# A change to a kernel

A Trainium2 kernel in Tile. Each change is traced through the code before it is run; then its result is given, and at the end why.

## The inputs

From the reference program:

~~~python
D_MODEL = 1024
BATCH = 1
SEQ = 512
DEPTH = 2
CHUNK = 64
Q_BLOCK = 128
PLE_DIM = 256
MLA_HEADS = 4
MLA_NOPE = 64
MLA_ROPE = 32
MLA_V = 64
MLA_Q_RANK = 192
MLA_KV_RANK = 128
ROPE_THETA = 10000.0
DIFF_HEADS = 4
DIFF_QK = 64
DIFF_V = 2 * DIFF_QK
SB_HEADS = 4
SB_D = 64
REL_BUCKETS = 32
REL_MAX_DIST = 128
N_EXPERTS = 16
N_GROUPS = 4
EXPERTS_PER_GROUP = N_EXPERTS // N_GROUPS
TOP_K = 2
D_EXPERT = 512
MLA_IN = MLA_Q_RANK + MLA_KV_RANK + MLA_ROPE
DIFF_IN = 2 * DIFF_HEADS * 2 * DIFF_QK + DIFF_HEADS * DIFF_V
SB_IN = 3 * SB_HEADS * SB_D
D_IN = MLA_IN + DIFF_IN + SB_IN
D_MIX = MLA_HEADS * MLA_V + DIFF_HEADS * DIFF_V + SB_HEADS * SB_D
DEEPNORM_ALPHA = (2 * DEPTH) ** 0.25
DEEPNORM_BETA = (8 * DEPTH) ** -0.25
EPS = 1e-5
NEG_INF = -1e30
kernel_name = "hybrid_chunk_causal_mla_diff_stickbreak_moe"
~~~

The reference program's inputs, by name, type and shape:

~~~text
x: float32 [1, 512, 1024]
p: float32 [2, 1, 512, 256]
positions: int32 [1, 512]
w_in: float32 [2, 1024, 2656]
mla_q_norm: float32 [2, 192]
mla_w_uq: float32 [2, 192, 384]
mla_kv_norm: float32 [2, 128]
mla_w_ukv: float32 [2, 128, 512]
diff_lambda_q1: float32 [2, 64]
diff_lambda_k1: float32 [2, 64]
diff_lambda_q2: float32 [2, 64]
diff_lambda_k2: float32 [2, 64]
diff_subln: float32 [2, 128]
rel_bias: float32 [32, 4]
w_o: float32 [2, 1024, 1024]
ln1_g: float32 [2, 1024]
ln1_b: float32 [2, 1024]
router_w: float32 [1024, 16]
router_b: float32 [16]
w_gate: float32 [2, 16, 1024, 512]
w_up: float32 [2, 16, 1024, 512]
w_down: float32 [2, 16, 512, 1024]
ple_proj: float32 [2, 256, 1024]
ple_gate: float32 [2, 1024, 1024]
ln2_g: float32 [2, 1024]
ln2_b: float32 [2, 1024]
~~~

## The kernel

This version passes the check below. Parts that the changes do not touch are left out, as marked.

~~~python
import math
from contextlib import ExitStack
from fractions import Fraction
import concourse.bass as bass
import concourse.tile as tile
from concourse import mybir
from concourse._compat import with_exitstack
F32 = mybir.dt.float32
F32R = mybir.dt.float32r
BF = mybir.dt.bfloat16
I32 = mybir.dt.int32
U32 = mybir.dt.uint32
AF = mybir.ActivationFunctionType
OP = mybir.AluOpType
# ... lines 15 to 17 left out
L, S, D, NT = 2, 512, 1024, 4
NE, DE = 16, 512
ALPHA = (2 * L) ** 0.25
LINE = 640
CAP = 112
# ... lines 23 to 34 left out
def constants():
# ... lines 36 to 51 left out
    for x in range(LINE):
        rel = x - 511
        onehot[[b for t, b in STEPS if t is None or rel >= t][-1], x] = 1.0
# ... lines 55 to 67 left out
def tile_kernel(ctx, tc, A, out):
    nc = tc.nc
    V, SC, PE, G = nc.vector, nc.scalar, nc.tensor, nc.gpsimd
    f32 = lambda ap: ap.bitcast(F32)
    one = ctx.enter_context(tc.tile_pool(name="one", bufs=1))
    w2 = ctx.enter_context(tc.tile_pool(name="w2", bufs=5))
    w4 = ctx.enter_context(tc.tile_pool(name="w4", bufs=4))
    sm = ctx.enter_context(tc.tile_pool(name="sm", bufs=4))
    ps = ctx.enter_context(tc.tile_pool(name="ps", bufs=2, space=bass.MemoryType.PSUM))
    dr = ctx.enter_context(tc.tile_pool(name="dr", bufs=1, space=bass.MemoryType.DRAM))
    FLEX = (10, 13)
    MRING = [(4, 6), (14, 15), (5, 7)]
    TEMP = 11
    LAST = 8
    TPOS = 3
    SLOTS = [i for i in range(15) if i not in (*FLEX, TEMP, LAST)]
    RA = one.tile([128, len(SLOTS), 2048], F32R, name="RA")
    NRAW = 3
    RAW = one.tile([128, NRAW, 2048], F32, name="RAW")
    VB = one.tile([128, 4096], F32, name="VB")
    CT = one.tile([128, C_KEEP], F32, name="CT")
    IDB = one.tile([128, 128], BF, name="IDB")
    STB = one.tile([128, 128], BF, name="STB")
    CHB = one.tile([128, 64], BF, name="CHB")
    IOB = one.tile([128, 128], BF, name="IOB")
    TRB = one.tile([128, 128], BF, name="TRB")
    ONB = one.tile([128, 128], BF, name="ONB")
# ... lines 95 to 100 stand in the diff
    lnp = ctx.enter_context(tc.tile_pool(name="lnp", bufs=1))
    RW = one.tile([128, 8, 32], F32R, name="RW")
    RB = one.tile([128, 16], F32, name="RB")
    ID = CT[:, C_ID:C_ID + 128]
    col = lambda k: CT[:, k:k + 1]
    bias_d = dr.tile([4, 128, 1280], F32, name="bias_d")
    row_d = dr.tile([4, LINE], F32, name="row_d")
    line_d = dr.tile([4, 128, LINE], F32, name="line_d")
    tab_d = dr.tile([3, 16, 512], F32, name="tab_d")
# ... lines 110 to 116 stand in the diff
    def trp():
        return ps.tile([128, 4, 128], F32, tag="tr", name="trp")
    def after(later, earlier, wait=mybir.DependencyClass.NoSync):
        for e in earlier:
            tc.add_manual_dep(later.ins, e.ins.name, mybir.DependencyInfo(wait, mybir.DependencyReason.DATA),
                              reason="order")
    def hint(label):
        E = mybir.EngineType
        tc.mark_branch_hint_location(label, "LikelyTaken", engines=[E.PE, E.DVE, E.Activation, E.Pool, E.SP])
    def R(slot, off, n, k=None):
        ap = (RA[:, SLOTS.index(slot)] if slot in SLOTS else state[f"slot{slot}"])[:, off:off + n]
        return ap.rearrange("p (k n) -> p k n", k=k) if k else ap
    def bc(src, n):
        return bass.AP(tensor=src.tensor, offset=src.offset, ap=[[0, 128], [1, n]])
    def column(src, n):
        return bass.AP(tensor=src.tensor, offset=src.offset, ap=[[1, n], [1, 1]])
    k512 = lambda t: t.rearrange("p (k c) -> p k c", c=512)
    k256 = lambda t: t.rearrange("p (k c) -> p k c", c=256)
    tsl = lambda t: slice(t * 128, (t + 1) * 128)
    def take(name, dtype, tag="LN"):
        state[name] = lnp.tile([128, 2048], dtype, name=name, tag=tag)
    state = {"ring": [0, 1, 2], "hold": [], "first": [], "copies": []}
    take("LN", F32)
    def raw_chunk(pieces, n):
        i = state["ring"].pop(0)
        state["ring"].append(i)
        t = (RAW[:, i] if i < NRAW else state[f"raw{i}"])[:, :n]
        for view, src in pieces:
            d = nc.sync.dma_start(view(t), src)
            state["last_load"] = d
            if state["hold"]:
                after(d, state["hold"], mybir.DependencyClass.Sync)
        return t
    def split(src, hi, lo, scale=None):
        if scale is None:
            return [SC.copy(hi, src), V.tensor_sub(lo, src, f32(hi))]
        return [SC.activation(hi, src, AF.Copy, scale=scale),
                V.scalar_tensor_tensor(lo, src, scale, f32(hi), op0=OP.mult, op1=OP.subtract)]
    def convert(raw, pair, n):
        hi, lo = R(pair[0], 0, n), R(pair[1], 0, n)
        for a in range(0, n, 1024):
            b = min(n, a + 1024)
            after(SC.copy(hi[:, a:b], raw[:, a:b]), state["copies"])
            after(V.tensor_sub(lo[:, a:b], raw[:, a:b], f32(hi[:, a:b])), state["first"])
        return hi, lo
    def chunk512(src, pair):
        hi, lo = convert(raw_chunk([(k512, src)], 2048), pair, 2048)
        return k512(hi), k512(lo)
    def mm3(o, sh, sl, mh, ml, start, stop):
        PE.matmul(o, sh, mh, start=start, stop=False)
        PE.matmul(o, sh, ml, start=False, stop=False)
        return PE.matmul(o, sl, mh, start=False, stop=stop)
    HS = (0, 1, 2, 3)
    def hT(part, k):
        return R(HS[2 * part + k // 4], (k % 4) * 512, 512)
    def rows_to_T(row, t, tags=("tr", "tr")):
        subs, his = [], []
        for g in range(2):
            p = acc(tags[g]).rearrange("p (j n) -> p j n", j=4)
            for j in range(4):
                PE.transpose(p[:, j], row[:, tsl(4 * g + j)], ID)
            hi, lo = [R(HS[2 * i + g], 0, 2048, 4)[:, :, tsl(t)] for i in range(2)]
            done = split(p, hi, lo)
            subs.append(done[1])
            his.append(done[0])
        return subs, his
    def base(t, a=0, b=1024):
        return VB[:, t * 1024 + a:t * 1024 + b]
    VD = VB[:, :2048].rearrange("p (t n) -> p t n", t=4)
    VS = VB[:, 2048:3072].rearrange("p (t n) -> p t n", t=4)
    VM = RAW[:, 2, 1024:].rearrange("p (t n) -> p t n", t=4)
    SC.dma_start(CT, A["consts"][:, :C_KEEP])
    masks = w4.tile([128, C_ALL - C_KEEP], F32, name="masks", tag="w4")
    SC.dma_start(masks, A["consts"][:, C_KEEP:])
    pos = A["positions"]
    place = lambda t: base((t + 2) % NT)
    loads = []
    for t in range(NT):
        if t == 1:
            first_raw = raw_chunk([(k256, A["w_in"][0].rearrange("(k p) c -> p k c", p=128)[:, :, 2400:2656])], 2048)
            loads.append(state["last_load"])
        d = nc.sync.dma_start(place(t), A["x"][0, tsl(t), :])
        after(d, loads[-1:] if t else [])
# ... lines 200 to 210 left out
    W_IN = [A["w_in"][l].rearrange("(k p) c -> p k c", p=128) for l in range(L)]
    def first_chunks(l):
        raw = first_raw if l == 0 else raw_chunk([(k256, W_IN[l][:, :, 2400:2656])], 2048)
        hi, lo = convert(raw, (5, 7), 2048)
        return k256(hi), k256(lo)
    def value_chunks(l):
        return [chunk512(W_IN[l][:, 4 * i:4 * i + 4, 1376:1888], ((4, 6), (5, 7))[i]) for i in range(2)]
    def layer_params(l):
        q = G if l == 0 else nc.sync
# ... lines 220 to 226 left out
        lv = w2.tile([128, 4, 64], F32, name="lv", tag="w2")
# ... lines 228 to 231 left out
        V.tensor_reduce(le, lv[:, 0:4:2], axis=AX.X, op=OP.add)
        return gq, le
    first = first_chunks(0)
    MAGIC = 1.5 * 2.0 ** 23
    def nearest(o, x, unit):
        V.tensor_scalar(o, x, MAGIC * unit, None, op0=OP.add)
        V.tensor_scalar(o, o, -MAGIC * unit, None, op0=OP.add)
    def axpy(o, x, s, y):
        V.scalar_tensor_tensor(o, x, s, y, op0=OP.mult, op1=OP.add)
    def rotary_tables():
        p64 = w2.tile([128, 64], I32, name="p64", tag="w2")
        G.dma_start(p64, bass.AP(tensor=pos.tensor, offset=pos.offset, ap=[[0, 16], [64, 8], [1, 64]]))
        ag = w4.tile([128, 10, 64], F32, name="ag", tag="w4")
        ang, t0, d1, d2, r0, hh, mm_, ll, kk = (ag[:, i] for i in range(9))
        V.tensor_copy(ang, p64)
        V.tensor_scalar(ang, ang, col(K_INV), None, op0=OP.mult)
# ... lines 248 to 260 left out
        V.tensor_scalar(ll, d1, c1[2], None, op0=OP.mult)
# ... lines 262 to 276 left out
        SC.activation(cos_t, cos_t, AF.Sin, scale=-1.0, bias=halfpi)
        V.tensor_scalar(neg_t, sin_t, -1.0, None, op0=OP.mult)
        for i, t in enumerate((cos_t, neg_t, sin_t)):
            G.dma_start(tab_d[i].rearrange("f (c n) -> (f c) n", c=8), t)
    def router_weights():
        rwr = w2.tile([128, 8, 16], F32, name="rwr", tag="w2")
        G.dma_start(rwr, A["router_w"].rearrange("(k p) e -> p k e", p=128))
        split(rwr, RW[:, :, :16], RW[:, :, 16:])
        G.dma_start(RB, bc(A["router_b"], 16))
    def bias_lines():
        relb = sm.tile([32, 4], F32, name="relb", bufs=1)
        G.dma_start(relb, A["rel_bias"])
        oneh = w4.tile([32, LINE], F32, name="oneh", tag="w4")
        G.dma_start(oneh, A["onehot"])
        ln = w4.tile([4, LINE], F32, name="ln", tag="w4")
        for a, b in ((0, 512), (512, LINE)):
            p = acc()
            PE.matmul(p[:4, :b - a], relb, oneh[:, a:b], start=True, stop=True)
# ... lines 295 to 299 left out
    def position_flag():
        prow = w2.tile([1, 512], I32, name="prow", tag="w2")
        G.dma_start(prow, bass.AP(tensor=pos.tensor, offset=pos.offset, ap=[[512, 1], [1, 512]]))
        it = w2.tile([1, 512], I32, name="it", tag="w2")
        G.iota(it, pattern=[[-1, 512]], base=0, channel_multiplier=0)
        after(V.tensor_tensor(it, it, prow, op=OP.add), state["first"])
        V.tensor_tensor(it, it, prow[:, 0:1].to_broadcast([1, 512]), op=OP.bitwise_xor)
        df = w2.tile([1, 512], F32, name="df", tag="w2")
        V.tensor_scalar(df, it, 0.0, None, op0=OP.not_equal)
        mxd = sm.tile([1, 1], F32, name="mxd", bufs=1)
        V.tensor_reduce(mxd, df, axis=AX.X, op=OP.max)
# ... lines 311 to 313 left out
    def relative_bias(flag):
        for qb in range(4):
            n = 128 * (qb + 1)
            G.dma_start(bias_d[:, :, B_AT[qb]:B_AT[qb] + n].rearrange("h p n -> p h n"),
# ... lines 318 to 320 left out
        with tc.If(odd > 0):
            kf = state["LN"][:, :1024].rearrange("p (a n) -> p a n", a=2)
            rel = state["LN"][:, 1024:].rearrange("p (a n) -> p a n", a=2)
            made = w4.tile([128, 2, 512], F32, name="made", tag="w4")
            sums = [w4.tile([128, 2, 512], F32, name="sums4", tag="w4") for _ in range(2)]
# ... lines 326 to 339 left out
            for qb in range(4):
# ... lines 341 to 344 left out
                G.memset(made[:, 0, :n], 1.0)
                for i, (_, b) in enumerate(STEPS):
                    here, beyond = made[:, i % 2, :n], made[:, 1 - i % 2, :n]
                    if i + 1 < len(STEPS):
                        G.tensor_scalar(beyond, rel[:, 0, :n], float(STEPS[i + 1][0]), None, op0=OP.is_ge)
                        G.tensor_tensor(here, here, beyond, op=OP.subtract)
# ... lines 351 to 357 left out
    for l in range(L):
# ... lines 359 to 379 left out
        ring = [(4, 6), (5, 7)]
        def turn(ring=ring):
            ring.append(ring.pop(0))
            return ring[-1]
        def in_chunk(ranges, pair=None):
# ... lines 385 to 390 left out
            hi, lo = convert(raw_chunk(pieces, 8 * n), pair or turn(), 8 * n)
# ... lines 392 to 397 left out
        def proj_qk(q0, k0, qslot, kslot, ko, pair=None):
# ... lines 399 to 423 left out
        def to_PT(P, n, eng):
# ... lines 425 to 428 left out
            src = p.rearrange("p a b -> p (a b)")[:, :n]
# ... lines 430 to 434 left out
        def attend_sb(j, heads):
            av = acc("av")
# ... lines 437 to 456 left out
        def attend_diff(h, heads, pending=None):
# ... lines 458 to 461 left out
            if h % 2 == 0:
                LN = state["LN"]
                nc.sync.dma_start(LN[:, :1280], bias_d[h])
                bias = [LN[:, B_AT[qb]:B_AT[qb] + 128 * qb + 128] for qb in range(4)]
            else:
                bt = w2.tile([128, 512], F32, name="bt", tag="w2")
                LN = state["LN"]
# ... lines 469 to 495 left out
            on = w2.tile([128, 4, 128], F32, name="on", tag="w2")
# ... lines 497 to 518 left out
        def project_mla():
# ... lines 520 to 522 left out
            split(pa1, cq[0][0], cq[0][1], gq[:, 0:1])
            sq = w4.tile([128, 2, 512], F32, name="sq", tag="w4")
# ... lines 525 to 527 left out
            split(pa2, cq[1][0], cq[1][1], gq[:, 1:2])
            SC.activation(sq[:64, 1], pa2[:64], AF.Square)
            ROPE = RAW[:, 2, :1024].rearrange("p (a n) -> p a n", a=2)
# ... lines 531 to 534 left out
            kr = w4.tile([128, 2, 512], F32, name="kr", tag="w4")
# ... lines 536 to 539 left out
            split(kr[64:96, 0], MQK[0][2][64:96], MQK[0][3][64:96])
            for h in range(1, 4):
                G.dma_start(R(h, 1024, 1024)[64:96], R(0, 1024, 1024)[64:96])
            ckg = w2.tile([128, 512], F32, name="ckg", tag="w2")
            SC.activation(ckg, pb, AF.Copy, scale=gq[:, 2:3])
            sqk = w2.tile([128, 512], F32, name="sqk", tag="w2")
            SC.activation(sqk, pb, AF.Square)
            return ROPE, (sq, sqk, ckg)
        def latent_norm(sq, sqk, ckg):
            stp = acc("s")
            for t in range(NT):
                PE.matmul(stp[:, 4 + t:5 + t], sqk[:, tsl(t)], ONF[:, :1], start=True, stop=True)
            for t in range(NT):
                PE.matmul(stp[:, t:t + 1], sq[:, 0, tsl(t)], ONF[:, :1], start=True, stop=False)
                PE.matmul(stp[:, t:t + 1], sq[:64, 1, tsl(t)], ONF[:64, :1], start=False, stop=True)
            nv = sm.tile([128, 8], F32, name="nv", bufs=1)
            V.tensor_scalar(nv[:, :4], stp[:, :4], 1.0 / 192, EPS, op0=OP.mult, op1=OP.add)
            V.tensor_scalar(nv[:, 4:], stp[:, 4:8], 1.0 / 128, EPS, op0=OP.mult, op1=OP.add)
            nr = sm.tile([128, 8], F32, name="nr", bufs=1)
            G.tensor_tensor(nr, nv, HALF, op=OP.pow)
            V.tensor_scalar(rsq[:, 0], nr[:, :4], 96 ** -0.5, None, op0=OP.mult)
            V.tensor_scalar(rsq[:, 1], nr[:, :4], -(96 ** -0.5), None, op0=OP.mult)
            dg = w2.tile([128, 4, 128], F32, name="dg", tag="w2")
            for t in range(NT):
                V.tensor_scalar(dg[:, t], ID, nr[:, 4 + t:5 + t], None, op0=OP.mult)
            prb = acc("s")
            PE.matmul(prb, ONF, dg.rearrange("p t n -> p (t n)"), start=True, stop=True)
            V.tensor_tensor(ckg, ckg, prb, op=OP.mult)
            split(ckg, ck[0], ck[1])
        def up_mla(ROPE):
            uq, ukv = A["mla_w_uq"][l], A["mla_w_ukv"][l]
            raw = raw_chunk([(lambda t: t[:, 0:384], uq[0:128]), (lambda t: t[:64, 384:768], uq[128:192]),
                             (lambda t: t[64:, 384:768], uq[0:64]), (lambda t: t[:, 768:1280], ukv)], 1280)
            UN, UR, UKV = [], [], []
            for s_ in turn():
# ... lines 575 to 578 left out
            rq = raw[:, :768].rearrange("p (k h n) -> p k h n", k=2, h=4)
            for kt in range(2):
                split(rq[:, kt, :, 64:96], UR[0][:, kt], UR[1][:, kt])
                split(rq[:, kt, :, 0:64], UN[0][:, kt], UN[1][:, kt])
            rk = raw[:, 768:].rearrange("p (h s n) -> p s h n", s=2, h=4)
            for i in range(2):
                split(rk[:, i], UKV[0][:, i], UKV[1][:, i])
            p = acc()
            for kt in range(2):
                mm3(p, m2(UR[0][:, kt]), m2(UR[1][:, kt]), cq[kt][0], cq[kt][1], kt == 0, kt == 1)
            qs = RAW[:, 2, 1024:].rearrange("p (a n) -> p a n", a=2)
# ... lines 590 to 593 left out
            split(qs[:, 0], qr_hl[0], qr_hl[1])
            for h in range(4):
                G.dma_start(R(h, 0, 1024)[64:96], R(10, 1024, 1024)[32 * h:32 * h + 32])
            return UN, UKV
        def up_rest(UN, UKV):
            for j in range(2):
                p = acc()
# ... lines 601 to 603 left out
                for o in range(2):
                    split(p[64 * o:64 * o + 64], MQK[2 * j + o][0][:64], MQK[2 * j + o][1][:64])
            for j in range(2):
                p = acc()
                mm3(p, m2(UKV[0][:, 0, 2 * j:2 * j + 2]), m2(UKV[1][:, 0, 2 * j:2 * j + 2]), ck[0], ck[1], True, True)
                for o in range(2):
                    split(p[64 * o:64 * o + 64], MQK[2 * j + o][2][:64], MQK[2 * j + o][3][:64])
            for t in range(NT):
                p = acc()
                mm3(p[:, :256], ck[0][:, tsl(t)], ck[1][:, tsl(t)], m2(UKV[0][:, 1]), m2(UKV[1][:, 1]), True, True)
                SC.copy(VM[:, t], p[:, :256])
        def attend_mla(qb):
            n = 128 * (qb + 1)
            av = acc("av").rearrange("p (j n) -> p j n", j=4)
            for j in range(2):
                pts = []
                for o in range(2):
                    h = 2 * j + o
                    s = scores(*MQK[h], qb, rows=96)
                    PE.matmul(s[:, n - 64:n], IDB, CHB, start=False, stop=True)
# ... lines 624 to 627 left out
                    P = w2.tile([128, 512], F32, name="P", tag="w2")
                    z = sm.tile([128, 1], F32, name="z")
                    exps.append(SC.activation(P[:, :n], s[:, :n], AF.Exp, bias=nb, scale=rsq[:, 0, qb:qb + 1],
# ... lines 631 to 635 left out
                for kb in range(qb + 1):
                    for o in range(2):
                        PE.matmul(av[64 * o:64 * o + 64, j], VM[:, kb, (2 * j + o) * 64:(2 * j + o + 1) * 64],
                                  pts[o][:, tsl(kb)], start=kb == 0, stop=kb == qb)
            for j in range(2):
                split(av[:, j], MIX[j][0][:, tsl(qb)], MIX[j][1][:, tsl(qb)])
# ... lines 642 to 647 left out
        def zero_sums():
            if l > 0:
                return
            zero = w4.tile([128, 1024], F32, name="zero", tag="w4")
            G.memset(zero, 0.0)
            for i in range(L):
                for t in range(NT):
                    nc.sync.dma_start(y_d[i][tsl(t), :], zero)
# ... lines 656 to 663 left out
        state["copies"] = []
# ... lines 665 to 671 left out
        state["hold"], state["first"] = [], []
        lam = SC.activation(le, le, AF.Exp)
        after(lam, sig)
        V.scalar_tensor_tensor(nlam, le[:, 1:2], -lam_init, le[:, 0:1], op0=OP.add, op1=OP.subtract)
# ... lines 676 to 685 left out
        def w_o_chunk(ks, half, pair):
            pieces = [(lambda v, i=i: k512(v)[:, i:i + 2], w_o[:, ks[i]:ks[i] + 2, half * 512:(half + 1) * 512])
                      for i in (0, 2)]
            hi, lo = convert(raw_chunk(pieces, 2048), pair, 2048)
            return {k: (k512(hi)[:, i], k512(lo)[:, i]) for i, k in enumerate(ks)}
        def project_o(WO, half, t, ks, scale, total=None):
            p = acc()
            for k in ks:
                mm3(p, MIX[k][0][:, tsl(t)], MIX[k][1][:, tsl(t)], WO[k][0], WO[k][1], k == ks[0], k == ks[-1])
            b = base(t, 512 * half, 512 * half + 512)
            if total is None:
                V.scalar_tensor_tensor(b, b, scale, p, op0=OP.mult, op1=OP.add)
            else:
                V.tensor_tensor_reduce(b, p, b, scale=scale, scalar=0.0, op0=OP.add, op1=OP.add, accum_out=total)
# ... lines 700 to 702 left out
        todo = [(half, t) for half in range(2) for t in (3, 2, 0, 1)]
        def next_weights():
            WO.append(w_o_chunk(EARLY, len(WO), wop[len(WO)]))
        for c in ORDER:
            if c == "m":
                ROPE, stats = project_mla()
                wop.append(ring[-1])
                finish()
            elif c == "r":
                ups = up_mla(ROPE)
                latent_norm(*stats)
                wop.append(ring[-1])
            elif c == "u":
                up_rest(*ups)
            elif c == "E":
                next_weights()
                for t in (3, 2):
                    nc.sync.dma_start(base(t), h_src[tsl(t), :])
                for i in range(2):
                    half, t = todo.pop(0)
                    project_o(WO[half], half, t, EARLY, ALPHA)
            else:
                finish = attend_diff(int(c), dq[int(c)], finish if c == "2" else None)
        nc.sync.dma_start(state["LN"][:, :1024], bc(A["ln1_g"][l], 1024))
        nc.sync.dma_start(state["LN"][:, 1024:], bc(A["ln1_b"][l], 1024))
        next_weights()
        for t in (0, 1):
            nc.sync.dma_start(base(t), h_src[tsl(t), :])
# ... lines 731 to 735 left out
        for half, t in todo:
            project_o(WO[half], half, t, EARLY, ALPHA)
        WO = [w_o_chunk(LATE, half, ((4, 6), (10, 13))[half]) for half in range(2)]
        mring = MRING[:]
        prow_ = w4.tile([128, 4, 256], F32, name="prow_", tag="w4")
        nc.sync.dma_start(prow_, A["p"][l, 0].rearrange("(t p) d -> p t d", p=128))
        pT = [[R(12, 512 * (2 * i + kd), 512) for kd in range(2)] for i in range(2)]
        for kd in range(2):
            p = trp()
            for t in range(NT):
                PE.transpose(p[:, t], prow_[:, t, tsl(kd)], ID)
            split(p.rearrange("p a b -> p (a b)"), pT[0][kd], pT[1][kd], 0.5)
        wg = A["ple_gate"][l].rearrange("(k p) c -> p k c", p=128)
        wp = A["ple_proj"][l].rearrange("(k p) c -> p k c", p=128)
        def proj_weights(q):
            pr_ = w2.tile([128, 512], F32, name="pr_", tag="w2")
            nc.sync.dma_start(k256(pr_), wp[:, :, q * 256:(q + 1) * 256])
            pj = w4.tile([128, 2, 512], F32R, name="pj", tag="w4")
            split(pr_, pj[:, 0], pj[:, 1])
            return [k256(pj[:, i]) for i in range(2)]
# ... lines 756 to 761 stand in the diff
                mm3(p[:, :256], hT(0, k)[:, tsl(t)], hT(1, k)[:, tsl(t)], g0[0][:, k], g0[1][:, k], k == 0, k == 7)
            for kd in range(2):
                mm3(p[:, 256:], pT[0][kd][:, tsl(t)], pT[1][kd][:, tsl(t)], pj[0][:, kd], pj[1][:, kd],
                    kd == 0, kd == 1)
            th = w2.tile([128, 512], F32, name="th", tag="w2")
            SC.activation(th[:, :256], p[:, :256], AF.Tanh, scale=0.5)
            prod = V.scalar_tensor_tensor(th[:, :256], th[:, :256], 1.0, p[:, 256:], op0=OP.add, op1=OP.mult)
# ... lines 769 to 774 stand in the diff
        def first_norm(t):
            row = base(t)
            sums = sm.tile([128, 3], F32, name="sums")
            for half in range(2):
                project_o(WO[half], half, t, LATE, 1.0, sums[:, half:half + 1])
            nm = sm.tile([128, 1], F32, name="nm")
            V.tensor_scalar(nm, sums[:, 0:1], sums[:, 1:2], -1.0 / 1024, op0=OP.add, op1=OP.mult)
            sq = RAW[:, 2, :1024]
            squares[t] = SC.activation(sq, row, AF.Square, bias=nm, accum_out=sums[:, 2:3])
            z = w4.tile([128, 1024], F32, name="z", tag="w4")
            V.scalar_tensor_tensor(z, row, nm, LN[:, :1024], op0=OP.add, op1=OP.mult)
            ve = sm.tile([128, 1], F32, name="ve")
            V.tensor_scalar(ve, sums[:, 2:3], 1.0 / 1024, EPS, op0=OP.mult, op1=OP.add)
            rs = sm.tile([128, 1], F32, name="rs")
            pows[t] = G.tensor_tensor(rs, ve, HALF[:, 0:1], op=OP.pow)
            for i in range(2):
                c = slice(512 * i, 512 * i + 512)
                V.scalar_tensor_tensor(row[:, c], z[:, c], rs, LN[:, 1024 + c.start:1024 + c.stop],
                                       op0=OP.mult, op1=OP.add)
            nc.sync.dma_start(h1_d[l][tsl(t), :], row)
        def logits(t):
            for k in range(8):
                PE.matmul(plg[:, t, :32], hT(0, k)[:, tsl(t)], RW[:, k], start=k == 0, stop=False)
                PE.matmul(plg[:, t, :16], hT(1, k)[:, tsl(t)], RW[:, k, :16], start=False, stop=k == 7)
        plg = None
        for c in MLA_REST.split():
# ... lines 801 to 803 left out
            elif c[0] == "n":
                first_norm(t)
            elif c[0] == "t":
                subs, his = rows_to_T(base(t), t, tags=("tr", "av"))
            elif c[0] == "l":
                if plg is None:
                    plg = acc("av").rearrange("p (t e) -> p t e", t=4)
                logits(t)
        for e in exps:
            after(e, [lam])
        state["ring"] = [0, 1, 2]
        ew0 = gate_weights(0, (5, 7)), proj_weights(0)
# ... lines 816 to 821 left out
        SC.activation(sco, sco, AF.Exp, scale=-1.0)
        V.tensor_scalar(sco, sco, 1.0, None, op0=OP.add)
        V.reciprocal(sco, sco)
        sel = T4("sel")
        V.tensor_tensor(sel, sco, RB[:, None, :].to_broadcast([128, 4, 16]), op=OP.add)
        g4 = lambda ap: ap.rearrange("p t (g e) -> p (t g) e", g=4)
        pr = w2.tile([128, 16, 6], F32, name="pr6", tag="w2")
        e4 = g4(sel)
        V.tensor_tensor(pr[:, :, 0:3], e4[:, :, 0:3], e4[:, :, 1:4], op=OP.add)
        V.tensor_tensor(pr[:, :, 3:5], e4[:, :, 0:2], e4[:, :, 2:4], op=OP.add)
        V.tensor_tensor(pr[:, :, 5:6], e4[:, :, 0:1], e4[:, :, 3:4], op=OP.add)
# ... lines 833 to 835 left out
        V.tensor_reduce(fm, grs, axis=AX.X, op=OP.max)
# ... lines 837 to 840 left out
        V.tensor_reduce(fm, key, axis=AX.X, op=OP.max)
# ... lines 842 to 849 left out
        for t in range(NT):
            V.max(top[:, t], msk[:, t])
        for t in range(NT):
# ... lines 853 to 860 left out
        V.tensor_tensor(mb, oh[:, 0], oh[:, 1], op=OP.add)
        prk = acc("av")
        rkv = prk[:, :64].rearrange("p (t e) -> p t e", t=4)
        for t in range(NT):
            PE.matmul(rkv[:, t], TRB, mb[:, t], start=True, stop=t == 0)
            for u in range(t):
                PE.matmul(rkv[:, t], ONB, mb[:, u], start=False, stop=u == t - 1)
        for t in range(NT):
            PE.matmul(prk[:, 64:80], ONB, mb[:, t], start=t == 0, stop=t == 3)
# ... lines 870 to 876 left out
        V.tensor_reduce(rank, c8(tmp), axis=AX.X, op=OP.add)
        def slot_tables(j, name):
            pv = acc("av")
            ohs = w2.tile([128, 8, 128], BF, name="ohs", tag="w2")
            for i in range(8):
                made = V.tensor_scalar(ohs[:, i], IOB, float(CAP + 128 * (j - 1) if j else 0), rank[:, i:i + 1],
                                       op0=OP.add, op1=OP.is_equal)
                for m in range(2):
                    PE.matmul(pv[:, :16], ohs[:, i], c8(B)[:, i, 16 * m:16 * m + 16], start=i + m == 0, stop=i + m == 8)
            ti = sm.tile([128, 16], I32, name=f"ti{name}", bufs=1)
            V.tensor_scalar(ti, pv[:, :16], 1024.0, None, op0=OP.add)
            if j == 0:
                gate_parts(made)
            for i in range(8):
                PE.matmul(pv[:, 32:80], ohs[:, i], c8(B)[:, i, 32:], start=i == 0, stop=i == 7)
            vv = sm.tile([128, 48], F32, name="vv", bufs=1)
            SC.copy(vv, pv[:, 32:80])
            gs = sm.tile([128, 16], F32, name=f"gs{name}", bufs=1)
            V.tensor_add(gs, vv[:, :16], vv[:, 16:32])
            V.tensor_add(gs, gs, vv[:, 32:])
            return ti, gs, made
        def gate_parts(made):
            after(V.tensor_tensor(tmp, oh, sco[:, None].to_broadcast([128, 2, 4, 16]), op=OP.mult), [made])
            gate = sm.tile([128, 2, 4], F32, name="gate", bufs=1)
            g8 = gate.rearrange("p c t -> p (c t)")
            V.tensor_reduce(g8, c8(tmp), axis=AX.X, op=OP.add)
            den = sm.tile([128, 4], F32, name="den", bufs=1)
            V.tensor_add(den, gate[:, 0], gate[:, 1])
            V.reciprocal(den, den)
            V.tensor_tensor(gate, gate, den[:, None].to_broadcast([128, 2, 4]), op=OP.mult)
            for i in range(3):
                gb = sm.tile([128, 8], BF, name="gb", bufs=2)
                V.tensor_copy(gb, g8)
                if i < 2:
                    V.tensor_sub(g8, g8, gb)
# ... lines 912 to 919 stand in the diff
        V.tensor_copy(cmi, cmx)
        def gather(dst, idx):
            G.indirect_dma_start(out=dst, out_offset=None, in_=h1_d[l],
                                 in_offset=bass.IndirectOffsetOnAxis(ap=idx.bitcast(U32), axis=0),
                                 bounds_check=S - 1, oob_is_err=False)
        def scatter(src, idx, dst):
            G.indirect_dma_start(out=dst, out_offset=bass.IndirectOffsetOnAxis(ap=idx.bitcast(U32), axis=0),
                                 in_=src, in_offset=None, bounds_check=S - 1, oob_is_err=False, compute_op=OP.add)
# ... lines 928 to 937 stand in the diff
                for jj in range(4):
# ... lines 939 to 956 stand in the diff
                    if between and k == BETWEEN:
                        between([made])
            return p
        def overflow():
            most = nc.values_load(cmi[0:1, 0:1], min_val=0, max_val=S)
            with tc.If(most > CAP, label=f"over{l}"):
                for j in range(1, 5):
# ... lines 964 to 974 stand in the diff
                        for i in range(2):
                            ix = sm.tile([128, 1], I32, name=f"ix{i}")
                            nc.sync.dma_start(ix, ov_d[l][i, j, bass.ds(e, 1), :].rearrange("e s -> s e"))
                            idx.append(ix)
                        xg = w4.tile([128, 1024], F32, name="xg", tag="w4")
                        G.memset(xg, 0.0)
                        gather(xg, idx[0])
                        xt = w4.tile([128, 8, 128], F32, name="xt", tag="w4")
                        for g in range(2):
                            p = trp()
                            for jj in range(4):
                                PE.transpose(p[:, jj], xg[:, tsl(4 * g + jj)], ID)
                            SC.copy(xt[:, 4 * g:4 * g + 4], p)
                        pgu = []
                        for w in (wgt, wup):
                            p = acc("s")
                            for i in range(2):
                                nc.sync.dma_start(
                                    W, w[bass.ds(e, 1), :, 4 * i:4 * i + 4].rearrange("e p k c -> (e p) k c"))
                                for k in range(4):
                                    PE.matmul(p, xt[:, 4 * i + k], W[:, k], start=i + k == 0, stop=i + k == 4)
                            pgu.append(p)
                        sg = w2.tile([128, 512], F32, name="sg", tag="w2")
                        SC.activation(sg, pgu[0], AF.Silu)
                        V.tensor_tensor(sg, sg, pgu[1], op=OP.mult)
                        p = trp()
                        for kd in range(4):
                            PE.transpose(p[:, kd], sg[:, tsl(kd)], ID)
                        ht = w2.tile([128, 4, 128], F32, name="ht", tag="w2")
                        SC.copy(ht, p)
                        yt = w4.tile([128, 1024], F32, name="yt", tag="w4")
                        for half in range(2):
                            c = slice(half * 512, half * 512 + 512)
                            nc.sync.dma_start(W, wdn[bass.ds(e, 1), :, :, c].rearrange("e p k c -> (e p) k c"))
                            p = acc("s")
# ... lines 1010 to 1018 stand in the diff
            state["ring"].append(NRAW + i)
# ... lines 1020 to 1032 stand in the diff
            def turn_hidden(earlier):
                for i in range(2):
                    x = w2.tile([128, 512], F32R, name=f"ht{i}", tag="w2")[:, :4 * CAP]
                    turned.append(x.rearrange("p (k n) -> p k n", k=4))
                p = trp()
                for kd in range(4):
                    after(PE.transpose(p[:, kd, :CAP], sg[:, tsl(kd)], ID[:CAP, :CAP]), earlier)
                return split(p[:, :, :CAP], *turned)
            def ln2_weights():
                take("LN", F32)
# ... lines 1043 to 1049 stand in the diff
                    mm3(p, turned[0][:, kd], turned[1][:, kd], hi[:, kd], lo[:, kd], kd == 0, kd == 3)
                return p
# ... lines 1052 to 1073 stand in the diff
                    q = EMBEDS[e]
                    weights = gate_weights(q, turn(mring)), proj_weights(q)
# ... lines 1076 to 1082 stand in the diff
                for half in range(2):
                    p = down(half, acc("s")[:CAP])
# ... lines 1085 to 1091 stand in the diff
        LN = state["LN"]
        chain = {}
        def norm_sums(t):
# ... lines 1095 to 1103 stand in the diff
            chain["m", t] = V.tensor_scalar(nm, sums[:, 0:1], sums[:, 1:2], -1.0 / 1024, op0=OP.add, op1=OP.mult)
            SC.activation(base(t), row, AF.Square, bias=nm, accum_out=sums[:, 2:3])
            return row, sums, nm
        def norm_scale(t, row, sums, nm):
            chain["z", t] = V.scalar_tensor_tensor(row, row, nm, LN[:, :1024], op0=OP.add, op1=OP.mult)
            ve = sm.tile([128, 1], F32, name="ve")
            chain["v", t] = V.tensor_scalar(ve, sums[:, 2:3], 1.0 / 1024, EPS, op0=OP.mult, op1=OP.add)
            rs = sm.tile([128, 1], F32, name="rs")
            chain["p", t] = G.tensor_tensor(rs, ve, HALF[:, 0:1], op=OP.pow)
            return rs
        def norm_out(t, row, rs):
            if t in ON_POOL:
                for i in range(2):
                    c = slice(512 * i, 512 * i + 512)
                    SC.activation(row[:, c], row[:, c], AF.Copy, scale=rs)
                    G.tensor_tensor(row[:, c], row[:, c], LN[:, 1024 + c.start:1024 + c.stop], op=OP.add)
            else:
                chain["f", t] = V.scalar_tensor_tensor(row, row, rs, LN[:, 1024:], op0=OP.mult, op1=OP.add)
            if l + 1 < L:
                nc.sync.dma_start(h2_d[l][tsl(t), :], row)
                rows_to_T(row, t)
            else:
# ... lines 1126 to 1135 stand in the diff
                norm_out(t - 1, *at[t - 1])
        norm_out(NT - 1, *at[NT - 1])
        order = [("x", 0, 0), ("x", 0, 1), ("m", 0), ("x", 1, 0), ("x", 1, 1), ("m", 1), ("z", 0), ("v", 0),
                 ("x", 2, 0), ("x", 2, 1), ("m", 2), ("z", 1), ("v", 1), ("f", 0), ("x", 3, 0), ("x", 3, 1), ("m", 3),
                 ("z", 2), ("v", 2), ("f", 1), ("z", 3), ("v", 3), ("f", 2), ("f", 3)]
        order = [a for a in order if a in chain]
        for a, b in zip(order, order[1:]):
            after(chain[b], [chain[a]])
        state["first"] = [chain["f", 3]]
        state["hold"] = y_in
_INS = ['x', 'p', 'positions', 'w_in', 'mla_q_norm', 'mla_w_uq', 'mla_kv_norm', 'mla_w_ukv',
        'diff_lambda_q1', 'diff_lambda_k1', 'diff_lambda_q2', 'diff_lambda_k2', 'diff_subln',
        'rel_bias', 'w_o', 'ln1_g', 'ln1_b', 'router_w', 'router_b', 'w_gate', 'w_up', 'w_down',
        'ple_proj', 'ple_gate', 'ln2_g', 'ln2_b']
def kernel(**inputs):
# ... lines 1151 to 1160 left out
    res = nc.dram_tensor("out_0_dram", (1, S, D), F32, kind="ExternalOutput").ap()
# ... lines 1162 to 1165 left out
~~~

## The check

Each version is built for the chip and then run in the instruction-level simulator with its race detector on. The run must end, and the outputs must be finite and agree with the reference within bounds. A version can fail by a data race, a semaphore race, a deadlock, NaN or inf, wrong values, a read of memory that it has not written, or a refusal by the build. The simulator fills memory that was never written with NaN and refuses most reads of bytes that still belong to an earlier tile. Tile gives a tile its slot at its first write; tiles of one tag take their slots in the order in which the code first writes them, while other ready work may be reordered; a deadlock over slots is found when the kernel is built. The race detector takes semaphore waits and drains, with what follows from them, as order. Queue order serves between TensorE's matmuls and transposes, except in the row-tile case below; on another engine it does not order a compute instruction's write after an earlier compute instruction's read, whatever the distance. It also counts as data races, when nothing orders them, two engines on one PSUM bank and 32-partition quadrant, reads included; two matmuls from different row tiles of one tiling mode into one bank and quadrant; and two Pool instructions in which different Q7 cores both read or both write the same 16 partitions, the cores being counted from each operand's start partition. A wait on an engine's compute instruction covers its earlier compute instructions. Most reads of SBUF or PSUM bytes last written under another tensor's name are refused, padding included.

## Change 1, to the kernel above

~~~diff
--- before.py
+++ after.py
@@ -95,6 +95,7 @@
     ONF = one.tile([128, 128], F32, name="ONF")
     MLA_FIRST = (3, 2)
     MLA_REST = "a1 a0 n3 n2 n1 t3 l3 n0 t2 l2 t1 l1 t0 l0"
+    FETCHED = (("u", 0, 0), ("u", 0, 1), ("d", 0, 0))
     LAST_RING = [(14, 12), (5, 7), (0, 2), (1, 3), (4, 6)]
     ON_POOL = (0,)
     HALF = one.tile([128, 8], F32, name="HALF")
@@ -110,7 +111,6 @@
     h1_d = [dr.tile([S, D], F32, name=f"h1_{i}") for i in range(L)]
     h2_d = [dr.tile([S, D], F32, name=f"h2_{i}") for i in range(L)]
     ov_d = [dr.tile([2, 4, NE, 128], I32, name=f"ov_{i}") for i in range(L)]
-    over_d = dr.tile([S, D], F32, name="over_d")
     y_d = [dr.tile([S, D], F32, name=f"y_{i}") for i in range(L)]
     def acc(tag="mm"):
         return ps.tile([128, 512], F32, tag=tag, name=tag)
@@ -756,6 +756,12 @@
         def gate_weights(q, pair):
             src = wg[:, :, q * 256:(q + 1) * 256]
             return [k256(x) for x in convert(raw_chunk([(k256, src)], 2048), pair, 2048)]
+        scaled = set()
+        def scale_columns(q):
+            scaled.add(q)
+            for t in range(NT):
+                b = base(t, 256 * q, 256 * q + 256)
+                SC.activation(b, b, AF.Copy, scale=ALPHA)
         def embed(q, t, g0, pj):
             p = acc("s" if q or t < 2 else "mm")
             for k in range(8):
@@ -769,6 +775,8 @@
             if q == 0 and t >= 2:
                 after(prod, [ohs_made])
             b = base(t, 256 * q, 256 * q + 256)
+            if q in scaled:
+                return V.tensor_tensor(b, b, th[:, :256], op=OP.add)
             V.scalar_tensor_tensor(b, b, ALPHA, th[:, :256], op0=OP.mult, op1=OP.add)
         pows, squares = {}, {}
         LN = state["LN"]
@@ -912,8 +920,6 @@
                 V.tensor_tensor(c8(B)[:, :, 32 + 16 * i:48 + 16 * i], c8(oh),
                                 gb[:, :, None].to_broadcast([128, 8, 16]), op=OP.mult)
         ti, gs, ohs_made = slot_tables(0, "")
-        for t in range(NT):
-            embed(0, t, *ew0)
         cmx = sm.tile([128, 1], F32, name="cmx", bufs=1)
         V.tensor_reduce(cmx, prk[:, 64:80], axis=AX.X, op=OP.max)
         cmi = sm.tile([128, 1], I32, name="cmi", bufs=1)
@@ -928,10 +934,15 @@
         wgt = A["w_gate"][l].rearrange("e (k p) c -> e p k c", p=128)
         wup = A["w_up"][l].rearrange("e (k p) c -> e p k c", p=128)
         wdn = A["w_down"][l].rearrange("e (k p) c -> e p k c", p=128)
-        def load_tokens(e):
-            xg = w4.tile([128, 1024], F32, name="xg", tag="w4")[:CAP]
+        def fetch_tokens(e):
+            if e == 0:
+                xg = raw_chunk([], 1024)[:CAP]
+            else:
+                xg = w4.tile([128, 1024], F32, name="xg", tag="w4")[:CAP]
             G.memset(xg, 0.0)
             gather(xg, ti[:CAP, e:e + 1])
+            return xg
+        def turn_tokens(e, xg):
             xh, xl = [R(8 + e % 2, o, 8 * CAP, 8) for o in (0, 1024)]
             for g in range(2):
                 p = trp()
@@ -939,18 +950,26 @@
                     PE.transpose(p[:, jj, :CAP], xg[:, tsl(4 * g + jj)], ID[:CAP, :CAP])
                 split(p[:, :, :CAP], xh[:, 4 * g:4 * g + 4], xl[:, 4 * g:4 * g + 4])
             return xh, xl
+        fetched = {}
+        def fetch_chunk(w, e, i):
+            src = wdn[e, :, :, i * 512:(i + 1) * 512] if w == "d" else {"g": wgt, "u": wup}[w][e, :, 4 * i:4 * i + 4]
+            return raw_chunk([(k512, src)], 2048)
         def expert_chunk(w, e, i):
-            src = wdn[e, :, :, i * 512:(i + 1) * 512] if w == "d" else {"g": wgt, "u": wup}[w][e, :, 4 * i:4 * i + 4]
-            return chunk512(src, turn(mring))
-        def first_matmul(w, e, xs, between=None):
+            if (w, e, i) == ("g", 0, 0):
+                state["first"], state["copies"] = [pows[0]], [squares[0]]
+            elif (w, e, i) == ("g", 0, 1):
+                state["first"], state["copies"] = [pows[0]], [his[-1]]
+            elif (w, e, i) == ("u", 0, 1):
+                state["first"] = [ohs_made]
+            raw = fetched.pop((w, e, i), None)
+            hi, lo = convert(fetch_chunk(w, e, i) if raw is None else raw, turn(mring), 2048)
+            if e == 0:
+                state["first"], state["copies"] = [], []
+            return k512(hi), k512(lo)
+        def first_matmul(w, e, xs, between=None, chunks=None):
             p = acc(("mm", "av")[e % 2])[:CAP]
             for i in range(2):
-                if (e, w) == (0, "g"):
-                    state["first"], state["copies"] = [pows[0]], [his[-1] if i else squares[0]]
-                if (e, w, i) == (0, "u", 1):
-                    state["first"] = [ohs_made]
-                hi, lo = expert_chunk(w, e, i)
-                state["first"], state["copies"] = [], []
+                hi, lo = chunks[i] if chunks else expert_chunk(w, e, i)
                 for kk_ in range(4):
                     k = 4 * i + kk_
                     made = mm3(p, xs[0][:, k], xs[1][:, k], hi[:, kk_], lo[:, kk_], k == 0, k == 7)
@@ -964,11 +983,8 @@
                     to, go, _ = slot_tables(j, "o")
                     nc.sync.dma_start(ov_d[l][0, j - 1].rearrange("e s -> s e"), to)
                     nc.sync.dma_start(ov_d[l][1, j - 1].rearrange("e s -> s e"), go.bitcast(I32))
-                zero = w4.tile([128, 1024], F32, name="zero", tag="w4")
-                G.memset(zero, 0.0)
-                for t in range(NT):
-                    nc.sync.dma_start(over_d[tsl(t), :], zero)
-                W = RAW[:, state["ring"][0]].rearrange("p (k c) -> p k c", k=4)
+                i = state["ring"][0]
+                W = (RAW[:, i] if i < NRAW else state[f"raw{i}"]).rearrange("p (k c) -> p k c", k=4)
                 with tc.For_i(0, NE, 1) as e:
                     for j in range(4):
                         idx = []
@@ -1010,9 +1026,7 @@
                             for kd in range(4):
                                 PE.matmul(p, ht[:, kd], W[:, kd], start=kd == 0, stop=kd == 3)
                             V.tensor_scalar(yt[:, c], p, idx[1].bitcast(F32), None, op0=OP.mult)
-                        scatter(yt, idx[0], over_d)
-                for t in range(NT):
-                    G.dma_start(base(t), over_d[tsl(t), :], accum_op=OP.add)
+                        scatter(yt, idx[0], y_d[l])
         take("slot15", F32R)
         for i, slot in enumerate(FLEX):
             take(f"raw{NRAW + i}", F32, str(slot))
@@ -1020,13 +1034,21 @@
         take(f"raw{NRAW + len(FLEX)}", F32, str(TEMP))
         state["ring"].insert(TPOS, NRAW + len(FLEX))
         BETWEEN = 3
-        EMBEDS = {2: 1, 6: 2, 10: 3}
-        xs = load_tokens(0)
-        pg = first_matmul("g", 0, xs)
+        more = l + 1 < L
+        EMBEDS = {2: 1, 6: 2} if more else {2: 1, 6: 2, 10: 3}
+        chunks = [expert_chunk("g", 0, i) for i in range(2)]
+        xg = fetch_tokens(0)
+        for c in FETCHED:
+            fetched[c] = fetch_chunk(*c)
+        for t in range(NT):
+            embed(0, t, *ew0)
+        overflow()
+        xs = turn_tokens(0, xg)
+        pg = first_matmul("g", 0, xs, chunks=chunks)
         for e in range(NE):
             sg = w2.tile([128, 512], F32, name="sg", tag="w2")[:CAP]
             SC.activation(sg, pg, AF.Silu)
-            xn = load_tokens(e + 1) if e + 1 < NE else None
+            xn = turn_tokens(e + 1, fetch_tokens(e + 1)) if e + 1 < NE else None
             pu = first_matmul("u", e, xs)
             V.tensor_tensor(sg, sg, pu, op=OP.mult)
             turned = []
@@ -1043,7 +1065,6 @@
                 for i, nme in enumerate(("ln2_g", "ln2_b")):
                     d = nc.sync.dma_start(state["LN"][:, 1024 * i:1024 * i + 1024], bc(A[nme][l], 1024))
                     after(d, [state["last_load"]])
-                    after(d, [y_in[2]], mybir.DependencyClass.Sync)
             def down(half, p):
                 hi, lo = expert_chunk("d", e, half)
                 for kd in range(4):
@@ -1052,22 +1073,26 @@
             def weigh(p, half):
                 SC.activation(yt[:, half * 512:(half + 1) * 512], p, AF.Copy, scale=gs[:CAP, e:e + 1])
             if e + 1 == NE:
-                take("last", F32, str(LAST))
-                pick, yt = state["last"][:, :512], state["last"][:CAP, 512:1536]
+                y_in = [G.dma_start(base(t), y_d[l][tsl(t), :], accum_op=OP.add) for t in range(NT)]
+                take("last", F32R, str(LAST))
+                pick = w2.tile([128, 512], F32R, name="pick", tag="w2")
+                yh, yl = state["last"][:CAP, :1024], state["last"][:CAP, 1024:]
                 for t in range(NT):
                     V.tensor_scalar(pick[:, tsl(t)], CT[:, C_IOTA:C_IOTA + 128], float(128 * t), tok,
                                     op0=OP.add, op1=OP.is_equal)
+                if more:
+                    ew3 = gate_weights(3, turn(mring)), proj_weights(3)
+                    embed(3, 0, *ew3)
                 cut = turn_hidden([])
                 for half in range(2):
+                    c = slice(512 * half, 512 * half + 512)
                     p = down(half, acc("mm")[:CAP])
-                    state["first"], state["copies"] = cut[1:], cut[:1]
-                    weigh(p, half)
+                    split(p, yh[:, c], yl[:, c], gs[:CAP, e:e + 1])
+                state["first"], state["copies"] = cut[1:], cut[:1]
                 state["ring"] = [i for i in state["ring"] if i < NRAW]
-                if l + 1 < L:
+                if more:
                     first = first_chunks(l + 1)
                 state["first"], state["copies"] = [], []
-                overflow()
-                y_in = [G.dma_start(base(t), y_d[l][tsl(t), :], accum_op=OP.add) for t in range(NT)]
                 ln2_weights()
             else:
                 if e in EMBEDS:
@@ -1076,7 +1101,16 @@
                     for t in range(NT):
                         embed(q, t, *weights)
                 if e == max(EMBEDS):
-                    mring[:] = LAST_RING
+                    if more:
+                        scale_columns(3)
+                    else:
+                        mring[:] = LAST_RING
+                if more and e + 3 == NE:
+                    i, slot = NRAW, FLEX[0]
+                    state["ring"].remove(i)
+                    take(f"slot{slot}", F32R, str(slot))
+                    at_ = [15 in pair for pair in mring].index(True)
+                    mring[at_] = (14, slot)
                 pg = first_matmul("g", e + 1, xn, turn_hidden)
                 xs = xn
                 yt = w4.tile([128, 1024], F32, name="yt", tag="w4")[:CAP]
@@ -1085,7 +1119,7 @@
                     weigh(p, half)
                 scatter(yt, ti[:CAP, e:e + 1], y_d[l])
             if e == NE - 2:
-                if l + 1 < L:
+                if more:
                     params = layer_params(l + 1)
                 tok = sm.tile([128, 1], F32, name="tok", bufs=1)
                 V.tensor_copy(tok, ti[:, NE - 1:])
@@ -1095,9 +1129,10 @@
             row = w4.tile([128, 1024], F32, name="row", tag="w4")
             sums = sm.tile([128, 3], F32, name="sums")
             for i in range(2):
-                p = acc(("s", "av")[i])
+                p = acc("av")
                 c = slice(512 * i, 512 * i + 512)
-                PE.matmul(p, pick[:CAP, tsl(t)], yt[:, c], start=True, stop=True)
+                PE.matmul(p, pick[:CAP, tsl(t)], yh[:, c], start=True, stop=False)
+                PE.matmul(p, pick[:CAP, tsl(t)], yl[:, c], start=False, stop=True)
                 chain["x", t, i] = V.tensor_tensor_reduce(row[:, c], p, base(t)[:, c], scale=1.0, scalar=0.0,
                                                           op0=OP.add, op1=OP.add, accum_out=sums[:, i:i + 1])
             nm = sm.tile([128, 1], F32, name="nm")
@@ -1126,10 +1161,14 @@
                 nc.sync.dma_start(out[0, tsl(t), :], row)
         at = {}
         for t in range(2):
+            if more and t:
+                embed(3, t, *ew3)
             at[t] = norm_sums(t)
         for t in range(NT):
             rs = norm_scale(t, *at[t])
             if t + 2 < NT:
+                if more:
+                    embed(3, t + 2, *ew3)
                 at[t + 2] = norm_sums(t + 2)
             at[t] = at[t][0], rs
             if t:
~~~

### Trace

1. The hunks, in order.
- `FETCHED`: three expert-0 chunks are loaded early into the raw ring.
- `over_d` is removed.
- `scale_columns`/`scaled`: a ScalarE scale of `base` columns; `embed` only adds when `q in scaled`.
- `embed(0, ...)` moves later.
- `load_tokens` splits into `fetch_tokens` (raw ring slot for e = 0) and `turn_tokens`.
- `fetch_chunk`/`expert_chunk`: `fetched` lookup and ordering hints.
- `overflow`: `W` may be a `raw{i}` tile; the scatter goes to `y_d[l]`.
- Before the loop: chunks, fetches, embeds, and `overflow()` moved ahead of the experts.
- `ln2_weights` loses a Sync wait.
- Last expert: `y_in` first; `last` becomes F32R; `pick` becomes an F32R `w2` tile; `ew3`.
- e = NE−3: `raw3` leaves the ring, tag "10" becomes `slot10`.
- `norm_sums`: bank tag "av", two matmuls; `embed(3, t)` interleaved.

2. Is a raw ring slot overwritten before its use? The ring is reset to [0,1,2]; `gate_weights(0, ...)` takes 0, giving [1,2,0]. Appending 3 and 4, then inserting 5 at `TPOS` 3, gives [1,2,0,5,3,4].
- g00 takes 1, g01 takes 2, both converted at once.
- `xg` takes 0, u00 takes 5, u01 takes 3, d00 takes 4. The ring is [1,2,0,5,3,4] again.
- `W` in `overflow` is `RAW[:, 1]`, whose g00 contents are already converted.
- `turn_tokens(0, xg)` reads slot 0.
- e = 0: u00 and u01 are popped and converted; g10 takes 1, g11 takes 2; d00 is popped; d01 takes 0, after `xg` was transposed.
- e = 1: u10 takes 5, u11 takes 3, g20 takes 4, all consumed earlier.
No live slot is reused.

3. `mring` starts [(4,6),(14,15),(5,7)], and `turn` hands out the front pair. g00 goes to (4,6), g01 to (14,15). `ew0` lives in (5,7) and is read by `embed(0, t)`, which precedes the u00 conversion into (5,7) at e = 0. u01 overwrites (4,6) after `pg` has been computed from it. The pairs are read before they are rewritten.

4. Pool counts across the `If`. The new tiles taken before `overflow()` are `raw3`, `raw4`, `raw5`, each with its own tag, and `slot15` on tag "LN". `pj` (w4) and `th` (w2) finish in the embeds. `xg` uses no pool. No "mm", "s", "tr" or "av" tile written before the `If` is read after it: `cmx` reads `prk`, an "av" tile, before it. The body needs at most three `w4` tiles of four. `slot15` follows `LN`, last read in `first_norm`, so its slot frees.

5. `y_d[l]` is zeroed by `zero_sums` in layer 0 for both layers. The loop scatter writes it, then the expert scatters, then `y_in` reads it. All go through the tile `y_d[l]`, and each later access depends on the earlier writes. At e = 15 no scatter is issued, so `y_in` sees experts 0 to 14 plus overflow.

6. Arithmetic for `more`. `EMBEDS` is {2:1, 6:2}; at e = 6 `scale_columns(3)` multiplies columns 768 to 1023 by `ALPHA`. `y_in` then adds, and `embed(3, t)` adds `th`. The sum is ALPHA·h + y + th, as before. `scaled` is rebuilt per layer, so layer 1 scales in `embed` at e = 10. `embed(3, t)` precedes `norm_sums(t)` for t = 0 (in the loop), 1, 2 and 3. `h1_d` was stored from `base` before the scale, a tracked read-then-write.

7. Does `ew3` survive `first_chunks(l + 1)`, which writes (5,7)? For l = 0, turns are numbered from 0, and turn n uses index n mod 3. Two turns come first; each e < 15 uses six, plus one at e = 2 and one at e = 6. Before e = 15 that is 2 + 90 + 2 = 94 turns. Turns 94 and 95 are u0 and u1; `gate_weights(3)` is turn 96, index 0, pair (4,6). d0 is turn 97, pair (14,10); d1 is turn 98, pair (5,7). `first_chunks` overwrites (5,7) after d1's matmuls, and (4,6) is untouched until the next layer.

8. Tag "10" handover at e = 13. `raw3` leaves the ring and has no held fetch. `slot10` is first written at turn 85: the u turns of e = 13 are 82 and 83, g is 84 and 85, and 85 mod 3 = 1. Its slot waits on `raw3`'s earlier conversions only. `slot15` is last read at turn 82's matmuls, which lets `take("LN")` get its slot; the removed Sync wait on `y_in[2]` ordered no shared bytes with `LN`. How the next layer takes tag "10" again lies in lines left out.

9. Tail pool pressure. w4 has four buffers: `pj` is held to `embed(3, 3)`. row0, row1 and row2 fill the rest; `embed(3, 3)` comes before `norm_sums(3)`, and `norm_out(0)` needs nothing from row3, so row3 gets a slot. w2 has five: `lv` is consumed into `le`; `pick` is held throughout; `sg`, `th`, `ht0` and `ht1` make five at the peak, `pr_` being freed by its split. `gq`'s pool lies in lines left out; if it is w2, `th` frees without needing `ht`, but `sg`, `pick`, `gq`, `ht0`, `ht1` still total five. PSUM: the "s" tiles of `embed` and the two "av" tiles of `norm_sums` alternate, `pg` of e = 15 on "av" being read by the Silu earlier. The manual `order` chain: ("x",2,0) follows ("v",0), and ("x",2,1) needs `embed(3, 2)`'s VectorE ops, which wait on no later chain member. No cycle forms.

10. Operand legality at the last expert. `pick` is F32R, written by `V.tensor_scalar` with `is_equal`, and values 0 and 1 are exact. `yh` and `yl` are written by the scaled `split`: ScalarE Copy with pointer scale `gs[:CAP, e:e + 1]`, then `scalar_tensor_tensor` with one PSUM input, all starting at partition 0; the same form runs with `gq[:, 0:1]`. Both matmul operands are F32R, K = 112, N = 512, one bank, start on the first only. Both halves of `yh` and `yl` are written under the name `last` before `norm_sums`. ScalarE and VectorE read one bank in `split`, ordered through `f32(hi)`.

11. Ordering hints. `after(..., [ohs_made])` for u01 and `[pows[0]]`, `[his[-1]]` for g00 and g01 point to earlier instructions. The u01 edge now crosses the `If` block, from an instruction after it to one before it, which agrees with block order. `xg` is memset then gathered on 112 partitions; unfilled rows stay zero.

12. Weighing. No certain fault appears. The possible ones, ranked: a slot cycle on w2 at e = 15, where the count reaches exactly five; then the reuse of RAW slots around `overflow()`; then the tag "10" handover. The riskiest new access is `embed(3, t)` reading `ew3` after `first_chunks(l + 1)` runs; it closes because `hi, lo = convert(raw, (5, 7), 2048)` writes (5,7) while turn 96 placed `ew3` in (4,6). The forecast is that the version passes.

Verdict before the run: it passes the check (chance of passing: 62 in 100).

### Result

The version passed the check.

## Why change 1 passed

A near version deadlocked:

~~~text
DeadlockException: Deadlock detected!
Tile xg_4683 (needed by I-4494, BassTileConditionalBlock from kernel.py::978) is waiting for a slot of tag 'w4' of pool 'w4' (bufs=4); only 1 of that tag's slots is held (by xg_4332), but this control-flow block can't start until as many are free as its body uses.
If the tiles on a line above must be live at the same time, raise bufs= for their tag or give some of them another tag.
  line 1198, in kernel: with tile.TileContext(nc) as tc:
~~~

From that version to this one:

~~~diff
--- before.py
+++ after.py
@@ -936,5 +936,8 @@
         wdn = A["w_down"][l].rearrange("e (k p) c -> e p k c", p=128)
         def fetch_tokens(e):
-            xg = w4.tile([128, 1024], F32, name="xg", tag="w4")[:CAP]
+            if e == 0:
+                xg = raw_chunk([], 1024)[:CAP]
+            else:
+                xg = w4.tile([128, 1024], F32, name="xg", tag="w4")[:CAP]
             G.memset(xg, 0.0)
             gather(xg, ti[:CAP, e:e + 1])
@@ -1032,5 +1035,5 @@
         state["ring"].insert(TPOS, NRAW + len(FLEX))
         BETWEEN = 3
-        more = False
+        more = l + 1 < L
         EMBEDS = {2: 1, 6: 2} if more else {2: 1, 6: 2, 10: 3}
         chunks = [expert_chunk("g", 0, i) for i in range(2)]
@@ -1088,5 +1091,5 @@
                 state["first"], state["copies"] = cut[1:], cut[:1]
                 state["ring"] = [i for i in state["ring"] if i < NRAW]
-                if l == 0:
+                if more:
                     first = first_chunks(l + 1)
                 state["first"], state["copies"] = [], []
@@ -1117,5 +1120,5 @@
                 scatter(yt, ti[:CAP, e:e + 1], y_d[l])
             if e == NE - 2:
-                if l == 0:
+                if more:
                     params = layer_params(l + 1)
                 tok = sm.tile([128, 1], F32, name="tok", bufs=1)
~~~

The weakest place is the move of `overflow()` ahead of the expert loop. It now stands between `xg = fetch_tokens(0)`, which writes expert 0's tokens, and `xs = turn_tokens(0, xg)`, which reads them, so `xg` is live across `tc.If(most > CAP, ...)`.

The deciding rule comes from the message. As the message puts it for tag "w4", this control-flow block can't start until as many slots are free as its body uses. The body takes `xg`, `xt` and `yt` on tag "w4" under `for j in range(4)`, which is 12 tiles for 4 slots. The message shows that three free slots were not enough.

In the near version expert 0's `xg` was a "w4" tile, likely `xg_4332`. Its slot frees only after `turn_tokens(0, xg)`, which follows the block, and the block waits for that slot, so the build reports a deadlock.

Here `xg = raw_chunk([], 1024)[:CAP]` puts the tokens in `RAW[:, 0]`, outside "w4". `pj` is last read in the `embed(0, t, *ew0)` calls, before the block. `W` takes ring slot 1, and slot 0 is next loaded by d01, after the transposes. Before the change, `overflow()` ran at the last expert, when every outer `xg` had already been read. A chip run is not run.

The trace in hindsight. Step 4 decided it by noting that expert 0's `xg` holds no "w4" slot; step 2 confirmed its ring slot. Step 4 also has a false count: "The body needs at most three `w4` tiles of four". The body takes 12 such tiles, and the message shows the block needs all four slots. By the trace's count the near version would have built. Step 12 therefore missed the riskiest place. The turn numbers 82, 85, 94 and 96 to 98 recount correctly. The tag "10" handover (step 8) and `gq`'s pool (step 9) rested on left-out lines; the pass shows that neither fails in the build or the simulator, and does not tell which pool holds `gq`.

To carry over. When a `tc.If` block is moved earlier, list every pool tile written before it and read after it. For each such tag, count all tiles the body takes, unrolled Python loops included, because, as the message puts it for "w4", the block can't start until as many slots are free as its body uses.
